# A change to a kernel

A Trainium2 kernel in Tile. Each change is traced through the code before it is run; then its result is given, and at the end why.

## The inputs

From the reference program:

~~~python
D_MODEL = 1024
BATCH = 1
SEQ = 256
DEPTH = 4
N_MIXERS = 3
N_HEADS = 16
HEAD_DIM = 64
ATTN_SCALE = HEAD_DIM ** -0.5
BLOCK = 128
NUM_BUCKETS = 32
MAX_DISTANCE = 2048
RMS_EPS = 1e-6
NEG_INF = -1e30
FORCE_SCORE = 1e9
DIL_CONFIGS = ((128, 1), (512, 4), (2048, 16))
N_DIL = len(DIL_CONFIGS)
A_IN = N_DIL * 3 * N_HEADS * HEAD_DIM
B_KV_HEADS = 2
B_WINDOW = 128
B_IN = (N_HEADS + 2 * B_KV_HEADS) * HEAD_DIM
C_KV_HEADS = 2
CMP_BLOCK = 32
CMP_STRIDE = 16
SEL_BLOCK = 64
N_SELECT = 16
C_WINDOW = 512
CMP_HIDDEN = 256
C_IN = N_HEADS * HEAD_DIM + 6 * C_KV_HEADS * HEAD_DIM + 3 * N_HEADS
D_FF = 2816
CONV_WIDTH = 3
N_A = (DEPTH + 2) // 3
N_B = (DEPTH + 1) // 3
N_C = DEPTH // 3
kernel_name = 'hybrid_dilated_sink_nsa_trunk'
_drawn_inputs = setup_inputs
def setup_inputs(seed: int = 0) -> dict:
    key = jax.random.key(seed)
    ks = jax.random.split(key, 17)
    HQ = N_HEADS * HEAD_DIM
    def nrm(k, shape, scale):
        return jax.random.normal(k, shape, jnp.float32) * scale
    return {
        'x': nrm(ks[0], (BATCH, SEQ, D_MODEL), 1.0),
        'rel_table': nrm(ks[1], (NUM_BUCKETS, N_HEADS), 0.3),
        'norm_gains': 1.0 + nrm(ks[2], (DEPTH, 4, D_MODEL), 0.05),
        'a_w_in': nrm(ks[3], (N_A, D_MODEL, A_IN), D_MODEL ** -0.5),
        'a_w_o': nrm(ks[4], (N_A, HQ, D_MODEL), HQ ** -0.5),
        'b_w_in': nrm(ks[5], (N_B, D_MODEL, B_IN), D_MODEL ** -0.5),
        'b_sinks': nrm(ks[6], (N_B, N_HEADS), 0.5),
        'b_w_o': nrm(ks[7], (N_B, HQ, D_MODEL), HQ ** -0.5),
        'c_w_in': nrm(ks[8], (N_C, D_MODEL, C_IN), D_MODEL ** -0.5),
        'c_cmp_pos': nrm(ks[9], (N_C, 2, CMP_BLOCK, HEAD_DIM), 0.1),
        'c_cmp_w1': nrm(ks[10], (N_C, 2, CMP_BLOCK * HEAD_DIM, CMP_HIDDEN), (CMP_BLOCK * HEAD_DIM) ** -0.5),
        'c_cmp_w2': nrm(ks[11], (N_C, 2, CMP_HIDDEN, HEAD_DIM), CMP_HIDDEN ** -0.5),
        'c_w_o': nrm(ks[12], (N_C, HQ, D_MODEL), HQ ** -0.5),
        'ffn_w_up': nrm(ks[13], (DEPTH, D_MODEL, 2 * D_FF), D_MODEL ** -0.5),
        'ffn_conv_w': nrm(ks[14], (DEPTH, CONV_WIDTH, 2 * D_FF), 0.5),
        'ffn_conv_b': nrm(ks[15], (DEPTH, 2 * D_FF), 0.01),
        'ffn_w_down': nrm(ks[16], (DEPTH, D_FF, D_MODEL), D_FF ** -0.5),
    }
def setup_inputs(seed=0):
    import zlib
    import numpy as np
    out = dict(_drawn_inputs(seed))
    spreads = {}
    factors = {'ffn_conv_b': 3.01}
    for name, (base, spread) in spreads.items():
        noise = np.random.default_rng([zlib.crc32(name.encode()), seed]).standard_normal(out[name].shape)
        drawn = base * np.exp(spread * noise) if base else spread * noise
        out[name] = __import__('jax').numpy.asarray(drawn.astype(out[name].dtype))
    for name, factor in factors.items():
        out[name] = (out[name] * factor).astype(out[name].dtype)
    return out
~~~

## The kernel

This version passes the check below. Parts that the changes do not touch are left out, as marked.

~~~python
import math
from contextlib import ExitStack
import numpy as np
import concourse.bass as bass
import concourse.tile as tile
from concourse import mybir
from concourse.masks import make_identity
F32 = mybir.dt.float32
F32R = mybir.dt.float32r
BF16 = mybir.dt.bfloat16
AF = mybir.ActivationFunctionType
ALU = mybir.AluOpType
AX = mybir.AxisListType
PSUM = bass.MemoryType.PSUM
DRAM = bass.MemoryType.DRAM
P = 128
D = 1024
KB = D // P
S = 256
H = 16
HD = 64
NPAIR = H // 2
DEPTH = 4
N_MIXERS = 3
D_FF = 2816
NFF = D_FF // P
NUM_BUCKETS = 32
MAX_DISTANCE = 2048
EPS = 1e-6
BIG = 1e30
DILATIONS = ((128, 1), (512, 4), (2048, 16))
ROW_B, ROW_C, NROW = 1024, 1408, 1792
SCALE = 0.125
UNIT = 1024
U = 1
EVERY = 1
HOLD = 8
AHEAD = 8
ACT_LAG = 3
ROWS = [slice(0, 64), slice(64, P)]
TILES = [slice(0, P), slice(P, S)]
TURNS = [slice(0, S, 2), slice(1, S, 2)]
WBUFS = 6
TUNED = {'DUPM': 'pool', 'EVC2': '0', 'EVC3': '0', 'CS': 'gg', 'CM': '13', 'BM': '13', 'FREE': '0', 'EVB1': '0', 'EVB4': '0', 'EVC1': '0', 'EVC4': '0', 'EVF': '0', 'BS': 'gv', 'AS': 'vv', 'AEV': '3', 'TAIL': '2', 'CH1': '1', 'CR4': '0', 'CR6': '0', 'BR4': '0', 'BR6': '1', 'XF': '5', 'XA': '4', 'XB': '4', 'XC': '2', 'PFH': '1', 'WARM': '0', 'RG': 'V', 'ORD': '1', 'E1': '3', 'G1': '1', 'X1': '1', 'GATE': 'G', 'CH0': '0', 'CW0': '9', 'CW1': '9', 'PB': '6', 'PTB': '3', 'VHB': '0', 'VHC': '0', 'BPO': '4', 'CPO': '4', 'BLAG': '1', 'CLAG': '1', 'FDB': 'v', 'FDC': 'v', 'FD': 'v', 'FDL': 'v', 'QB': '5', 'VB': '3', 'PA': '6', 'BA': '2', 'AO': '0', 'AQ': '3', 'AV': '0'}
XF = int(TUNED.get("XF", "3"))
XA = int(TUNED.get("XA", "3"))
XB = int(TUNED.get("XB", "3"))
XC = int(TUNED.get("XC", "2"))
def EV(x):
    return int(TUNED.get("EV" + x, "0" if x == "F" else "1"))
BB = int(TUNED.get("BB", "4"))
FREE = int(TUNED.get("FREE", "1"))
TAIL = int(TUNED.get("TAIL", "2"))
ORD = int(TUNED.get("ORD", "1"))
GATE = TUNED.get("GATE", "D")
PB = int(TUNED.get("PB", "8"))
PTB = int(TUNED.get("PTB", "2"))
VB = int(TUNED.get("VB", "3"))
QBUFS = int(TUNED.get("QB", "6"))
def opt(name, default):
    return TUNED.get(name, default)
MIXER = [i % N_MIXERS for i in range(DEPTH)]
def unit_cols(w, cols):
    return w[:, cols].reshape(KB, P, -1).transpose(1, 0, 2).reshape(P, -1)
def tok_units(w):
    n = w.shape[1]
    k = UNIT // n
    blocks = w.reshape(KB, P, n).transpose(1, 0, 2)
    return [blocks[:, i : i + k].reshape(P, -1) for i in range(0, KB, k)]
def a_units(w_in, w_o):
    HQ = H * HD
    out = []
    def qk(hp):
        for g in range(3):
            for i in range(2):
                c0 = (g * 3 + i) * HQ + hp * P
                out.append(unit_cols(w_in, slice(c0, c0 + P)))
    def v(hp, groups):
        for g in groups:
            c0 = (g * 3 + 2) * HQ + hp * P
            both = w_in[:, c0 : c0 + 2 * P].reshape(KB, P, 2 * P).transpose(1, 0, 2)
            for half in range(2):
                out.append(both[:, 4 * half : 4 * half + 4].reshape(P, -1))
    for hp in (0, 2, 4):
        v(hp, (0,))
    for hp in range(NPAIR):
        qk(hp)
        if hp in (0, 2, 4):
            v(hp, (1, 2))
    v(NPAIR - 2, range(3))
    out += [w_o[k * P : (k + 1) * P] for k in range(KB)]
    return out
def pair_cols(r):
    return np.concatenate([np.arange(r * HD, (r + 1) * HD), np.arange((8 + r) * HD, (9 + r) * HD)])
def b_units(w_in, w_o):
    HQ = H * HD
    out = tok_units(w_in[:, np.concatenate([pair_cols(r) for r in range(4)])])
    out += tok_units(w_in[:, HQ : HQ + 2 * P])
    out += [unit_cols(w_in, pair_cols(r)) for r in range(4, NPAIR)]
    out += [w_o[pair_cols(r)] for r in range(NPAIR)]
    return out
def c_units(w_in, w1, w_o):
    HQ = H * HD
# ... lines 104 to 110 left out
    for i in range(2):
        blocks = w1[i].reshape(16, P, 256)
        for c in range(4):
            out.append(blocks[4 * c : 4 * c + 4].transpose(1, 0, 2).reshape(P, -1))
    out += [unit_cols(w_in, pair_cols(r)) for r in range(4, NPAIR)]
    out += [w_o[pair_cols(r)] for r in range(NPAIR)]
    return out
def ff_units(w_up, w_down):
    out = tok_units(np.concatenate([w_up[:, c : c + P] for c in (0, D_FF, P, D_FF + P)], 1))
    out += tok_units(np.concatenate([w_up[:, c : c + P] for c in (2 * P, D_FF + 2 * P)], 1))
    for i in range(3, NFF):
        out.append(unit_cols(w_up, slice(i * P, (i + 1) * P)))
        out.append(unit_cols(w_up, slice(D_FF + i * P, D_FF + (i + 1) * P)))
    out += [w_down[k * P : (k + 1) * P] for k in range(NFF)]
    return out
def pack_weights(t, layers):
    units = []
    for i in layers:
        j = i // N_MIXERS
        if MIXER[i] == 0:
            units += a_units(t["a_w_in"][j], t["a_w_o"][j])
        elif MIXER[i] == 1:
            units += b_units(t["b_w_in"][j], t["b_w_o"][j])
        else:
            units += c_units(t["c_w_in"][j], t["c_cmp_w1"][j], t["c_w_o"][j])
        units += ff_units(t["ffn_w_up"][i], t["ffn_w_down"][i])
    if len(units) % U:
        units.append(np.zeros_like(units[0]))
    n = len(units) // U
    packed = np.empty((n, P, U, UNIT), np.float32)
    for k, u in enumerate(units):
        packed[k // U, :, k % U] = u
    return packed.reshape(n, P, U * UNIT)
def pack_conv(conv_w, conv_b):
    both = np.concatenate([conv_w, conv_b[:, None]], 1)
    return both.reshape(DEPTH, 4, 2, NFF, P).transpose(0, 4, 3, 2, 1).reshape(DEPTH, P, NFF * 8)
def t5_bucket(d):
    max_exact = NUM_BUCKETS // 2
    df = np.maximum(d, 1).astype(np.float32)
    large = max_exact + (
        np.log(df / np.float32(max_exact)) / np.float32(math.log(MAX_DISTANCE / max_exact)) * np.float32(NUM_BUCKETS - max_exact)
    ).astype(np.int32)
    large = np.minimum(large, NUM_BUCKETS - 1)
    return np.where(d < max_exact, d, large)
def shape_constants():
# ... lines 156 to 174 left out
    slot = (np.arange(P)[:, None] // 16 == np.arange(8)[None]).astype(np.float32)
    return onehot, np.concatenate([mask_c, any_c, slot], 1).copy()
def halves(first, end):
    cut = max(first, end - 2)
    return [(k, h) for k in range(first, cut) for h in range(2)] + [(k, h) for h in range(2) for k in range(cut, end)]
class Trunk:
    def __init__(self, ctx, tc, ins, out, layers):
        self.tc, self.nc, self.ctx, self.ins, self.out, self.layers = tc, tc.nc, ctx, ins, out, layers
        nc = self.nc
        def pool(name, bufs=1, space=None):
            kw = {} if space is None else {"space": space}
            return ctx.enter_context(tc.tile_pool(name=name, bufs=bufs, **kw))
        self.const = pool("const")
        self.work = pool("work")
        self.small = pool("small", 6)
        self.wpool = pool("weights")
        self.dram = pool("scratch", 1, DRAM)
        self.psum = pool("psum", 1, PSUM)
        self.unit = 0
        self.behind = []
        self.marks = []
        self.att_layer = None
        self.pool_every = 0
        self.vhi = 0
    def ps_mm(self, name):
        return self.psum.tile([P, 512], F32, tag="mm", bufs=2, name=name)
    def ps_one(self, name):
        return self.psum2.tile([P, 512], F32, tag="one", bufs=2, name=name)
    def ps_big(self, name):
        return self.psum2.tile([P, 2, 512], F32, tag="big", bufs=1, name=name)
    def ps_tr(self, name):
        return self.psum.tile([P, 512], F32, tag="tr", bufs=2, name=name)
    def ps_ot(self, name):
        return self.psum.tile([P, 512], F32, tag="ot", bufs=2, name=name)
    def ps_y(self, t, name):
        if t == 1 and self.two_banks:
            y = self.ps_big(f"y1_{name}")
            return [y[:, i] for i in range(2)]
        return [(self.ps_mm, self.ps_one)[t](f"y{t}_{i}_{name}") for i in range(2)]
    def split(self, hi, lo, src, engine=None, vh=False):
        if vh:
            self.nc.vector.tensor_copy(hi, src)
        else:
            self.nc.scalar.activation(hi, src, AF.Copy)
        (engine or self.nc.vector).tensor_tensor(lo, src, hi.bitcast(F32), op=ALU.subtract)
    def load(self, c):
        raw = self.wpool.tile([P, U * UNIT], F32, tag="raw", bufs=4, name=f"raw{c}")
        self.nc.sync.dma_start(raw, self.ins["weights"][c])
        return raw
    def next_unit(self, pool=None):
        nc = self.nc
        u = self.unit
        if u in self.at_unit:
            self.at_unit.pop(u)()
        self.unit += 1
        c, j = divmod(u, U)
        if j == 0:
            self.raw = self.ahead.pop(0) if self.ahead else self.load(c)
        pool, bufs = pool or (self.wpool, WBUFS)
        hi = pool.tile([P, UNIT], F32R, tag="wh", bufs=bufs, name=f"wh{u}")
        lo = pool.tile([P, UNIT], F32R, tag="wl", bufs=bufs, name=f"wl{u}")
        with ExitStack() as ctx:
            self.behind = [x for x in self.behind if u < x[0] + x[2]]
            for first, others, _ in self.behind:
                if u >= first:
                    for ins in others:
                        ctx.enter_context(self.tc.issue_after(ins))
            gp = self.pool_every and u % self.pool_every == 0
            vh = self.vhi and u % self.vhi == 0
            self.split(hi, lo, self.raw[:, j * UNIT : (j + 1) * UNIT], nc.gpsimd if gp else None, vh)
        return hi, lo
    def mm3(self, out, lhs, rhs, start, stop):
        lh, ll = lhs
        rh, rl = rhs
        mm = self.nc.tensor.matmul
        mm(out, lh, rh, start=start, stop=False)
        mm(out, lh, rl, start=False, stop=False)
        return mm(out, ll, rh, start=False, stop=stop)
    def setup(self):
        nc, ins = self.nc, self.ins
        self.h = [self.const.tile([P, D], F32, name=f"h{t}") for t in range(2)]
# ... lines 256 to 258 left out
        self.att_begin(self.layers[0])
        place = (self.att, "v", VB) if MIXER[self.layers[0]] == 0 else (self.att, "gain", 2)
        gain = self.gain(self.layers[0], 0, place, nc.sync)
        self.ahead = [self.load(0), self.load(1)]
        if int(TUNED.get("X1", "1")):
            self.ahead += [self.load(2), self.load(3)]
            nc.sync.dma_start(self.h[1], ins["x"][P:])
        else:
            nc.sync.dma_start(self.h[1], ins["x"][P:])
            self.ahead += [self.load(2), self.load(3)]
        self.ident = self.const.tile([P, P], F32, name="ident")
        make_identity(nc, self.ident)
        self.neg_half = self.const.tile([P, 1], F32, name="neg_half")
        nc.gpsimd.memset(self.neg_half, -0.5)
        return gain
    def bias_setup(self):
        nc, ins = self.nc, self.ins
        if self.rows is not None:
            return
        self.rows = self.dram.tile([H, NROW], F32, name="rows")
        with self.tc.tile_pool(name="setup", bufs=1) as sp:
            onehot = sp.tile([64, NROW], F32, name="onehot")
            nc.sync.dma_start(onehot, ins["onehot"])
            table = sp.tile([64, 32], F32, name="table")
            nc.gpsimd.memset(table, 1.0)
            nc.sync.dma_start(table[:NUM_BUCKETS, :H], ins["rel_table"])
            rows = sp.tile([H, NROW], F32, name="rows_sb")
# ... lines 286 to 290 left out
            nc.sync.dma_start(self.rows, rows)
    def toeplitz(self, dst, head, first, *dims):
        base = self.rows[0:1, 0:1]
        dims = dims or ([1, P], [1, dst.shape[-1]])
        src = bass.AP(base.tensor, base.offset + head * NROW + first, [list(x) for x in dims])
        self.nc.sync.dma_start(dst, src)
    def rstd(self, ms, name):
        nc = self.nc
        v = self.small.tile([P, 1], F32, tag="v", name=f"v_{name}")
        nc.vector.tensor_scalar(v, ms[:, 0:1], ms[:, 1:2], EPS, op0=ALU.add, op1=ALU.add)
        r = self.small.tile([P, 1], F32, tag="r", name=f"r_{name}")
        self.p_last = nc.gpsimd.tensor_tensor(r, v, self.neg_half, op=ALU.pow)
        return r
    def gain(self, layer, n, place, queue=None):
        pool, tag, bufs = place
        g = pool.tile([P, D], F32, tag=tag, bufs=bufs, name=f"gain{layer}_{n}")
        row = self.ins["norm_gains"][layer, n : n + 1]
        (queue or self.nc.gpsimd).dma_start(g, bass.AP(row.tensor, row.offset, [[0, P], [1, D]]))
        return g
    def square(self, ms, i, x, name):
        junk = self.work.tile([P, 512], BF16, tag="junk", bufs=1, name=f"junk_{name}_{i}")
        return self.nc.scalar.activation(junk, x, AF.Square, scale=D**-0.5, accum_out=ms[:, i : i + 1])
    def post_norm(self, t, y, g, name):
        nc = self.nc
        ms = self.small.tile([P, 2], F32, tag="ms", name=f"ms_{name}")
        z = self.work.tile([P, 2, 512], F32, tag="z", bufs=2, name=f"z_{name}")
        def gained(i):
            nc.vector.tensor_tensor(z[:, i], y[i], g[:, i * 512 : (i + 1) * 512], op=ALU.mult)
# ... lines 319 to 326 left out
    def pre_norm(self, t, g, name):
        nc = self.nc
        ms = self.small.tile([P, 2], F32, tag="ms", name=f"ms_{name}")
        for i in range(2):
            square = self.square(ms, i, self.h[t][:, i * 512 : (i + 1) * 512], name)
        z = self.work.tile([P, D], F32, tag="z", bufs=2, name=f"z_{name}")
        r = self.rstd(ms, name)
        for i in range(2):
            sl = slice(i * 512, (i + 1) * 512)
            last = nc.vector.scalar_tensor_tensor(z[:, sl], in0=self.h[t][:, sl], scalar=r, in1=g[:, sl], op0=ALU.mult, op1=ALU.mult)
        self.last = (square, last)
        return z
    def transpose_in(self, t, z, yT, name):
# ... lines 340 to 350 left out
        if t == 1:
            self.behind.append((self.unit, [hi.ins, lo.ins], AHEAD))
    def new_yT(self, name):
        return [self.work.tile([P, KB, S], F32R, tag=f"yT{i}", bufs=1, name=f"yT{i}_{name}") for i in range(2)]
    def proj(self, out, yT, unit):
        hi, lo = (u.rearrange("p (k n) -> p k n", k=KB) for u in unit)
        for k in range(KB):
            last = self.mm3(out, (hi[:, k], lo[:, k]), (yT[0][:, k], yT[1][:, k]), k == 0, k == KB - 1)
        return last
    def proj_tok(self, toks, out, yT, units, nk=4):
        for u, unit in enumerate(units):
            hi, lo = (w.rearrange("p (k n) -> p k n", k=nk) for w in unit)
            for k in range(nk):
                kb = u * nk + k
                x = [y[:, kb, toks] for y in yT]
                last = self.mm3(out, x, (hi[:, k], lo[:, k]), kb == 0, kb == len(units) * nk - 1)
        return last
    def early(self, yT, outs, late, more):
# ... lines 369 to 371 left out
        for t in range(2):
# ... lines 373 to 375 left out
            tok = self.work.tile([P, 512], F32, tag="z", bufs=2, name=f"tok{self.unit}_{t}")
            nc.scalar.activation(tok, both[t], AF.Copy)
            last = self.proj_tok(TILES[t], more[:, t * S : (t + 1) * S], yT, units[4:])
            with self.tc.issue_after(last.ins):
                for n in range(4):
                    nc.tensor.transpose(outs[n][:, t * P : (t + 1) * P], tok[:, n * P : (n + 1) * P], self.ident)
    def turn(self, more, n, after):
        nc = self.nc
        tok = self.work.tile([P, 512], F32, tag="z", bufs=2, name=f"tok{self.unit}")
        tok = tok[:, : 2 * n * P].rearrange("p (t n) -> p t n", t=2)
        nc.scalar.activation(tok, more.rearrange("p (t n) -> p t n", t=2)[:, :, : n * P], AF.Copy)
        out = self.ps_tr(f"turn{self.unit}")
        with self.tc.issue_after(after.ins):
            for t in range(2):
                for j in range(n):
                    nc.tensor.transpose(out[:, j * S + t * P : j * S + (t + 1) * P], tok[:, t, j * P : (j + 1) * P], self.ident)
        return out
    def rows_mm(self, y, xT, unit, half, start, stop):
        sl = slice(half * 512, half * 512 + 512)
        return self.mm3(y[half], xT, (unit[0][:, sl], unit[1][:, sl]), start, stop)
    @staticmethod
    def backwards(x):
        ap = [list(a) for a in x.ap]
        return bass.AP(x.tensor, x.offset + ap[-1][1] - 1, ap[:-1] + [[-1, ap[-1][1]]])
    def stats(self, n, name):
        return [self.small.tile([P, n], F32, tag=f"{w}{n}", bufs=6, name=f"{w}_{name}") for w in ("nm", "den")]
    def exps(self, p, s, bias, st, c, floor=BIG):
        nc = self.nc
        nm, den = (x[:, c : c + 1] for x in st)
        nc.vector.tensor_tensor_reduce(p, s, self.backwards(bias), -SCALE, floor, ALU.add, ALU.min, nm)
        self.marks.append(nc.scalar.activation(p, p, AF.Exp, bias=nm, scale=-1.0, accum_out=den))
    def later(self, mark, n=1):
        self.behind.append((self.unit, [mark.ins], n))
    def scale(self, p, rden, c, more=None, how="v"):
        if how == "a":
            assert more is None
            self.nc.scalar.activation(p, p, AF.Copy, scale=rden[:, c : c + 1])
            return
        eng = self.nc.gpsimd if how == "g" else self.nc.vector
        if more is None:
            eng.tensor_scalar(p, p, rden[:, c : c + 1], None, op0=ALU.mult)
        else:
            eng.tensor_scalar(p, p, rden[:, c : c + 1], more, op0=ALU.mult, op1=ALU.mult)
    def p_transposed(self, parts, name):
        nc = self.nc
        ps = self.ps_tr(f"pT_{name}")
        for i, x in enumerate(parts):
            nc.tensor.transpose(ps[:, i * P : (i + 1) * P], x, self.ident)
        n = len(parts) * P
        pt = self.att.tile([P, 2, self.pt_cols], F32R, tag="pt", bufs=self.pt_bufs, name=f"pt_{name}")
        self.split(pt[:, 0, :n], pt[:, 1, :n], ps[:, :n])
        return pt
    def pv(self, out, v, parts, name, start, stop):
        mm = self.nc.tensor.matmul
# ... lines 430 to 435 left out
        for i, x in enumerate((parts[2], parts[0], parts[1])):
            self.nc.tensor.transpose(ps[:, i * P : (i + 1) * P], x, self.ident)
        pt = self.pts[self.n_pt % len(self.pts)]
        self.n_pt += 1
        self.split(pt[0][:, P:], pt[1][:, P:], ps[:, : 3 * P])
        for kt in range(2):
            sl = slice(0, S) if kt else slice(S, 2 * S)
            for i in range(2):
                mm(out[:, 0], v[kt], pt[i][:, sl], start=start and kt == 0 and i == 0, stop=stop and kt == 1 and i == 1)
    def fold(self, o, a, ps, name, how):
        nc = self.nc
        me, other = ROWS[a], ROWS[1 - a]
        if self.padded:
            tmp = self.att.tile([P, S], F32, tag="tmp", bufs=2, name=f"tmp_{name}")
# ... lines 450 to 455 left out
        tmp = self.att.tile([P, 2, S], F32, tag="tmp", bufs=int(opt("TB", "1")), name=f"tmp_{name}")
# ... lines 457 to 463 left out
    def att_begin(self, L):
        if L == self.att_layer:
            return
        self.att_layer = L
        self.pt_cols = (4 if MIXER[L] == 0 else 3) * P
        self.p_bufs = (int(opt("PA", "6")), PB, 4)[MIXER[L]]
        self.pt_bufs = PTB if MIXER[L] == 1 else 2
        self.att_ctx = ExitStack()
        self.att = self.att_ctx.enter_context(self.tc.tile_pool(name="att", bufs=1))
        self.oT = [self.att.tile([P, NPAIR, S], F32R, name=f"oT{i}") for i in range(2)]
        self.padded = MIXER[L] and opt("PAD" + "ABC"[MIXER[L]], "1") == "1"
        if self.padded:
            self.pts = [[self.att.tile([P, 2 * S], F32R, name=f"pt{n}_{i}") for i in range(2)] for n in range(self.pt_bufs)]
# ... lines 477 to 480 left out
        self.s_last = None
        self.first = []
    def p_tiles(self, shapes, name):
        return [self.att.tile([P, *x], F32, tag=f"p{i}", bufs=self.p_bufs, name=f"p{i}_{name}") for i, x in enumerate(shapes)]
    def o_done(self, hp, o, turned=False):
        out = [x[:, hp] for x in self.oT]
        if turned:
            out = [x.rearrange("p (m t) -> p t m", t=2) for x in out]
            o = o.rearrange("p (t m) -> p t m", t=2)
        self.split(*out, o)
    def out_proj(self, name, more, gains=False):
        pool = self.att_ctx.enter_context(self.tc.tile_pool(name="more", bufs=1))
        if gains:
            self.prefetch(pool)
        units = []
        y = [None, None]
        def fetch(n):
            while len(units) < n:
                units.append(self.next_unit((pool, more) if len(units) >= NPAIR - more else None))
        self.fetch = fetch
        def part(t, k, half):
            if y[t] is None:
                y[t] = self.ps_y(t, name)
            x = [o[:, k, t * P : (t + 1) * P] for o in self.oT]
            return self.rows_mm(y[t], x, units[k], half, k == 0, k == NPAIR - 1)
        return part, y
    def out_early(self, part, k):
        for half in range(2):
            part(0, k, half)
    def out_done(self, part, y, done, finish):
        for k in range(NPAIR - HOLD):
            for half in range(2):
                part(1, k, half)
        for k, half in halves(done, NPAIR):
            last = part(0, k, half)
        finish(0, y)
        for k, half in halves(NPAIR - HOLD, NPAIR):
            with ExitStack() as ctx:
                if k >= FREE:
                    ctx.enter_context(self.tc.issue_after(self.turned.ins if k >= NPAIR - TAIL else last.ins))
                part(1, k, half)
        finish(1, y)
        self.att_ctx.close()
    def stacked(self, ps):
        nc = self.nc
        x = self.qks[self.n_qk % len(self.qks)]
        self.n_qk += 1
        for a in range(2):
# ... lines 529 to 536 left out
    def mixer_a(self, yT, L, finish, late):
        nc = self.nc
        self.att_begin(L)
        att = self.att
        qkt, vt = {}, {}
        def proj_qk(hp):
            for g in range(3):
                ps = (self.ps_tr if hp == g == 0 else self.ps_mm)(f"qk{L}_{hp}_{g}")
                for i in range(2):
                    self.proj(ps[:, i * S : (i + 1) * S], yT, self.next_unit())
                qkt[hp, g] = self.stacked(ps)
        def proj_v(jobs, late=None, then=None):
            units = [[self.next_unit() for _ in range(2)] for _ in jobs]
            tiles = [(self.ps_mm, self.ps_mm, self.ps_ot if late else self.ps_mm)[i](f"v{L}_{hp}_{g}") for i, (hp, g) in enumerate(jobs)]
            if late:
                for t in range(2):
                    if t == 1:
                        late()
                    for i in range(len(jobs)):
                        self.proj_tok(TILES[t], tiles[i][:, t * S : (t + 1) * S], yT, units[i])
            for i, (hp, g) in enumerate(jobs):
# ... lines 558 to 560 left out
                v = att.tile([P, 8, P], F32R, tag="v" if g else "v0", bufs=VB if g else 3, name=f"vt{L}_{hp}_{g}")
# ... lines 562 to 566 left out
        def attend_s(hp):
            for a in range(2):
                name = f"{L}_{hp}_{a}"
                head = 2 * hp + a
                ps = [att.tile([P, 4, P], F32, tag="p", bufs=self.p_bufs, name=f"p{name}_{t}") for t in range(2)]
                nm, den = self.stats(2, name)
                for t in range(2):
                    bias = att.tile([P, 4 * P], F32, tag="bias", bufs=int(opt("BA", "3")), name=f"bias{name}_{t}")
# ... lines 575 to 587 left out
                    p, mn = ps[t], nm[:, t : t + 1]
                    nc.vector.tensor_tensor_reduce(p, s[:, :, 0], self.backwards(bias), -SCALE, BIG, ALU.add, ALU.min, mn)
                    self.marks.append(nc.scalar.activation(p, p, AF.Exp, bias=mn, scale=-1.0, accum_out=den[:, t : t + 1]))
                nc.vector.reciprocal(den, den)
                for t in range(2):
                    self.scale(ps[t], den, t, None, opt("AS", "vv")[t])
                probs[hp, a] = ps
        def pv_near(hp, a, ps):
            p = probs[hp, a]
            pt = self.p_transposed([p[t][:, k] for k in range(2) for t in range(2)], f"{L}_{hp}_{a}_0")
            c = 2 * (hp % 2) + a
            v = [vt[hp, 0][:, 4 * k + c] for k in range(2)]
            pt = pt.rearrange("p h (k t m) -> p h k t m", k=2, t=2)
            nc.tensor.matmul(ps, v[0], pt[:, :, 0], start=True, stop=False)
            nc.tensor.matmul(ps[:, :, :, 64:], v[1], pt[:, :, 1, :, 64:], start=False, stop=False)
        def pv_far(hp, a, ps):
            p = probs.pop((hp, a))
            pt = self.p_transposed([p[t][:, 2 + g] for g in range(2) for t in range(2)], f"{L}_{hp}_{a}_1")
            c = 2 * (hp % 2) + a
            for g in range(2):
                for t in range(2):
                    x = pt[:, :, (2 * g + t) * P : (2 * g + t + 1) * P]
                    nc.tensor.matmul(ps[:, :, t], vt[hp, 1 + g][:, 4 * t + c], x, start=False, stop=g == t == 1)
        def out_tile(hp, a):
            return self.ps_ot(f"ot{L}_{hp}_{a}").rearrange("p (h t m) -> p h t m", h=2, t=2)
        def folded(hp, ots, how):
            o = att.tile([P, S], F32, tag="o", bufs=1, name=f"o{L}_{hp}")
            for a in range(2):
                self.fold(o[ROWS[a]], a, ots[a].rearrange("p h t m -> p h (t m)"), f"{L}_{hp}_{a}", how)
            self.o_done(hp, o, True)
        def attend_pv(hp, how):
            ots = []
            for a in range(2):
                ps = out_tile(hp, a)
                pv_near(hp, a, ps)
                pv_far(hp, a, ps)
                ots.append(ps)
            folded(hp, ots, how)
        proj_v([(hp, 0) for hp in (0, 2, 4)], late)
        self.bias_setup()
        qk_ctx = ExitStack()
        qkp = qk_ctx.enter_context(self.tc.tile_pool(name="qk", bufs=1))
        self.qks = [qkp.tile([P, 2, 3, S], F32R, name=f"qk{i}") for i in range(QBUFS)]
# ... lines 631 to 636 left out
        proj_qk(0)
        for hp in range(NPAIR - 2):
            attend_s(hp)
            if hp == 0:
# ... lines 641 to 643 left out
            if hp + 1 in (2, 4):
                proj_v([(hp + 1, 1), (hp + 1, 2)])
        hp = NPAIR - 2
        attend_s(hp)
        self.pool_every = int(opt("AQ", "0"))
# ... lines 649 to 652 left out
        def then(g):
            for a in range(2):
                if g == 0:
                    pv_near(hp, a, ots[a])
                if g == 2:
                    pv_far(hp, a, ots[a])
        proj_v([(hp, g) for g in range(3)], None, then)
        qk_ctx.close()
        self.pool_every = int(opt("AO", "0"))
        part, y = self.out_proj(f"o{L}", XA, True)
        for k in range(4):
            self.later(self.marks[-3 + k // 2])
            self.fetch(k + 1)
        folded(hp, ots, fd)
        attend_pv(hp + 1, opt("FDL", "v"))
        self.later(self.marks[-1], NPAIR + 4)
        self.fetch(NPAIR)
        for k in range(NPAIR - 1):
            with ExitStack() as ctx:
                if k >= 2:
                    ctx.enter_context(self.tc.issue_after(self.s_last.ins))
                self.out_early(part, k)
        self.pool_every = 0
        self.out_done(part, y, NPAIR - 1, finish)
    def proj_pair(self, yT, r, q, then=None):
        ps = (self.ps_tr if then else self.ps_mm)(f"q{self.unit}")
        for i in range(2):
            last = self.proj(ps[:, i * S : (i + 1) * S], yT, self.next_unit())
            if then and i == 0:
                then(last)
        self.q_done(q, r, ps)
    def q_done(self, q, r, ps):
        for a in range(2):
            me, other = ROWS[a], ROWS[1 - a]
            src = ps[me].rearrange("p (r s) -> p r s", r=2)
            self.nc.scalar.activation(q[me, r : r + 2, a], src, AF.Copy)
            self.nc.vector.tensor_tensor(q[other, r : r + 2, a], src, q[me, r : r + 2, a].bitcast(F32), op=ALU.subtract)
    def k_done(self, kd, kl, ps):
        nc = self.nc
        src = ps.rearrange("p (i s) -> p i s", s=S)
        for a in range(2):
            for half in range(2):
                nc.scalar.activation(kd[ROWS[half], :, a], src[ROWS[a]], AF.Copy)
            me = ROWS[a]
            nc.gpsimd.memset(kl[ROWS[1 - a], :, a].bitcast(F32), 0.0)
            nc.vector.tensor_tensor(kl[me, :, a], src[me], kd[me, :, a].bitcast(F32), op=ALU.subtract)
    def mm_s(self, out, q, k, start, stop):
        with ExitStack() as ctx:
            if self.s_last is not None and ORD:
                ctx.enter_context(self.tc.issue_after(self.s_last.ins))
            self.s_last = self.nc.tensor.matmul(out, q, k, start=start, stop=stop)
    def qk(self, out, q, k, kl):
        self.mm_s(out, q, k, True, False)
        self.mm_s(out, q, kl, False, True)
    def ps_s(self, one, name):
        return [(self.ps_one if one else self.ps_mm)(f"s{name}_{i}") for i in range(2)]
    def early_q(self, yT, q, late, more):
        tiles = [self.ps_mm(f"q{self.unit}_{r}") for r in range(2)]
        self.early(yT, [x[:, i * S : (i + 1) * S] for x in tiles for i in range(2)], late, more)
        for r in range(2):
            self.q_done(q, 2 * r, tiles[r])
    def pairs(self, yT, q, attend_s, attend_pv, L, finish, hook=None):
        part, y, done = None, None, 0
        self.n_out = 0
        self.marks = []
        for r in range(NPAIR):
            with ExitStack() as ctx:
                if r == 0:
                    for x in self.first:
                        ctx.enter_context(self.tc.issue_after(x.ins))
                attend_s(r)
            X = "BC"[MIXER[L] - 1]
            G = lambda k, d: int(TUNED.get(X + k, d))
            if r == 0:
                if MIXER[L] == 2:
                    self.pool_every = EV("C3")
            for c in range(2):
                if hook and r == G(f"H{c}", c):
                    hook[0](c)
                if hook and r == G(f"W{c}", c):
                    hook[1](c)
            if r == 0 and MIXER[L] == 2:
                self.proj_pair(yT, 4, q)
            if r == 0:
                self.proj_pair(yT, 6, q)
            if r == G("PO", 4):
                self.pool_every = EV("C4" if MIXER[L] == 2 else "B4")
                self.vhi = int(TUNED.get("VH" + X, "0"))
                part, y = self.out_proj(f"o{L}", XB if MIXER[L] == 1 else XC)
                per = len(self.marks) // (r + 1)
            if part:
                want = NPAIR if r == NPAIR - 1 else min(NPAIR, r + 1)
                while self.n_out < want:
                    self.later(self.marks[-1 - per if self.n_out <= r else -1])
                    self.n_out += 1
                    self.fetch(self.n_out)
            if r >= 1:
                attend_pv(r - 1)
            while part and done < r - G("LAG", 1):
                self.out_early(part, done)
                done += 1
        attend_pv(NPAIR - 1)
        self.later(self.marks[-1], 4)
        self.pool_every = self.vhi = 0
        self.out_done(part, y, done, finish)
    def mixer_b(self, yT, L, finish, late):
        nc, ins = self.nc, self.ins
        self.att_begin(L)
        att = self.att
        sink = att.tile([P, H], F32, name="sink")
        row = ins["b_sinks"][L // N_MIXERS : L // N_MIXERS + 1]
        nc.sync.dma_start(sink, bass.AP(row.tensor, row.offset, [[0, P], [1, H]]))
        nsink = att.tile([P, H], F32, name="nsink")
        nc.scalar.activation(nsink, sink, AF.Copy, scale=-1.0)
        q = att.tile([P, NPAIR, 2, S], F32R, name="q")
# ... lines 768 to 771 left out
        kd, kl = (att.tile([P, 1, 2, S], F32R, name=x) for x in ("kd", "kl"))
        self.proj_pair(yT, 4, q, lambda last: self.k_done(kd, kl, self.turn(more, 1, last)[:, :S]))
        v = att.tile([P, 4, P], F32R, name="v")
# ... lines 775 to 778 left out
        def attend_s(r):
# ... lines 780 to 782 left out
            for a in range(2):
                head = r + 8 * a
                bias = att.tile([P, 1, S], F32, tag="bias", bufs=BB, name=f"bias{name}_{a}")
# ... lines 786 to 794 left out
            e = self.small.tile([P, 4], F32, tag="e", bufs=4, name=f"e_{name}")
# ... lines 796 to 809 left out
        def attend_pv(r):
            o = att.tile([P, S], F32, tag="o", bufs=1, name=f"o{L}_{r}")
            for a in range(2):
                name = f"{L}_{r}_{a}"
                pp = probs.pop((r, a))
                ps = self.ps_ot(f"ot{name}").rearrange("p (h q) -> p h q", h=2)
                parts = [pp[0][:, 0], pp[1][:, 0, :P], pp[1][:, 0, P:]]
                self.pv(ps, [v[:, 2 * k + a] for k in range(2)], parts, name, True, True)
                self.fold(o[ROWS[a]], a, ps, name, opt("FDB", "p"))
            self.o_done(r, o)
        self.pairs(yT, q, attend_s, attend_pv, L, finish)
    def compress(self, att, ps, L, kc, vc, slot):
        nc, ins = self.nc, self.ins
        posT = att.tile([P, 2, 32], F32, name="posT")
        nc.sync.dma_start(posT, ins["cmp_pos"])
        w2 = att.tile([P, 2, 2, P], F32, name="w2")
        nc.sync.dma_start(w2, ins["cmp_w2"])
        cT = att.tile([P, 2, S + 32], F32, name="cT")
        nc.gpsimd.memset(cT[:, :, S:], 0.0)
        nc.scalar.activation(cT[:, :, :S], ps.rearrange("p (a b) -> p a b", a=2), AF.Copy)
        hid = att.tile([32, 2, 256], F32, name="hid")
        for i in range(2):
            xf = att.tile([P, 16, 2, 16], F32, tag="xf", bufs=1, name=f"xf{i}")
# ... lines 833 to 840 left out
            xs = [att.tile([P, 16, 32], F32R, tag=f"xs{j}", bufs=2, name=f"xs{i}_{j}") for j in range(2)]
# ... lines 842 to 854 left out
        hidT = att.tile([P, 2, 32], F32, name="hidT")
        if "T" in GATE: self.first = [nc.vector.tensor_copy(hidT.rearrange("p a b -> p (a b)"), ps[:, :64]), g1]
        else: self.first = [nc.scalar.activation(hidT.rearrange("p a b -> p (a b)"), ps[:, :64], AF.Copy)]
        hidV = att.tile([P, 2, 4, 32], F32, name="hidV")
        for k in range(2):
# ... lines 860 to 862 left out
        if "D" in GATE:
            self.first.append(last)
        if "G" in GATE:
            self.first = [g1]
        if "V" in GATE:
            self.first = [last]
        ps = self.ps_ot(f"cmp{L}")
        for k in range(2):
# ... lines 871 to 878 left out
        vhl = att.tile([P, P], F32R, name="vhl")
# ... lines 880 to 882 left out
    def mixer_c(self, yT, L, finish, late):
        nc, ins = self.nc, self.ins
        self.att_begin(L)
        att = self.att
        self.cst = att.tile([P, 280], F32, name="cst")
        nc.gpsimd.dma_start(self.cst, ins["masks"])
        slot = self.cst[:, 272:280]
        kc = [att.tile([P, 2, 32], F32R, name=f"kc{i}") for i in range(2)]
        for x in kc:
            nc.gpsimd.memset(x.bitcast(F32), 0.0)
        vc = att.tile([P, 8, P], F32R, name="vc")
        q = att.tile([P, NPAIR, 2, S], F32R, name="q")
# ... lines 895 to 898 left out
        v = att.tile([P, 8, P], F32R, name="v")
# ... lines 900 to 907 left out
        kd, kl = (att.tile([P, 2, 2, S], F32R, name=x) for x in ("kd", "kl"))
# ... lines 909 to 911 left out
        gT = self.work.tile([P, D], F32, tag="z", bufs=2, name="gT")[:, :S]
# ... lines 913 to 916 left out
        gate = att.tile([P, 2, 3 * H], F32, name="gate")
        nc.vector.tensor_scalar(gate, ps[:, :S].rearrange("p (t n) -> p t n", t=2)[:, :, : 3 * H], 0.5, 0.5, op0=ALU.mult, op1=ALU.add)
        self.pool_every = EV("C2")
        with self.tc.tile_pool(name="cmp", bufs=1) as cp:
            self.compress(cp, cc, L, kc, vc, slot)
        flats, pcs, probs = {}, {}, {}
        def compressed(c):
            lT = self.work.tile([P, D], F32, tag="z", bufs=2, name=f"lT{c}")[:, :S]
# ... lines 925 to 934 left out
            n = att.tile([P, 2, 8, 16], F32, tag="nc", bufs=1, name=f"nc{c}")
# ... lines 936 to 938 left out
            m = self.small.tile([P, 16], F32, tag="m16", bufs=2, name=f"mc{c}")
            nc.vector.tensor_reduce(m, n16, axis=AX.X, op=ALU.min)
            mb = bass.AP(m.tensor, m.offset, [list(m.ap[0]), [1, 16], [0, 16]])
            nc.vector.tensor_tensor(n16, n16, mb, op=ALU.subtract)
            nc.scalar.activation(flat, flat, AF.Exp, scale=-1.0)
            den = self.small.tile([P, 16], F32, tag="d16", bufs=2, name=f"dc{c}")
# ... lines 945 to 955 left out
        def weights(c):
            flat = flats.pop(c)
            ps = getattr(self, "ps_" + TUNED.get("PC", "tr"))(f"pc{L}_{c}")
            for t in range(2):
                nc.tensor.transpose(ps[:, t * P : (t + 1) * P], flat[:, t * P : (t + 1) * P], self.ident)
            pc = att.tile([P, 2, S], F32R, tag="pc", bufs=2, name=f"pc{c}")
            self.split(pc[:, 0], pc[:, 1], ps[:, :S])
            pcs[c] = pc
        def attend_s(r):
            for a in range(2):
                name = f"{L}_{r}_{a}"
                head = r + 8 * a
                bias = att.tile([P, 1, S], F32, tag="bias", bufs=BB, name=f"bias{name}")
# ... lines 969 to 979 left out
                CS = TUNED.get("CS", "vv")
                if "g" in CS:
                    gsel = gate[:, :, H + head : H + head + 1]
                    gsel = bass.AP(gsel.tensor, gsel.offset, [list(gsel.ap[0]), [3 * H, 2], [H, 2]])
                    rg = self.small.tile([P, 4], F32, tag="rg", bufs=4, name=f"rg_{name}")
                    (nc.gpsimd if "G" in TUNED.get("RG", "V") else nc.vector).tensor_tensor(rg.rearrange("p (t b) -> p t b", t=2), st[1].rearrange("p (t b) -> p t b", t=2), gsel, op=ALU.mult)
# ... lines 986 to 996 left out
        def attend_pv(r):
            o = att.tile([P, S], F32, tag="o", bufs=1, name=f"o{L}_{r}")
            for a in range(2):
                name = f"{L}_{r}_{a}"
                pp = probs.pop((r, a))
                ps = self.ps_ot(f"ot{name}").rearrange("p (h q) -> p h q", h=2)
                n = 2 * (r % 4) + a
                for br in range(2):
                    parts = [pp[0][:, br], pp[1][:, br, :P], pp[1][:, br, P:]]
                    self.pv(ps, [v[:, 4 * k + 2 * br + a] for k in range(2)], parts, f"{name}_{br}", br == 0, False)
                if r // 4 not in pcs:
                    weights(r // 4)
                pc = pcs[r // 4]
                if self.padded:
                    for i in range(2):
                        nc.tensor.matmul(ps[:, 0], vc[:, n], pc[:, i], start=False, stop=i == 1)
                else:
                    nc.tensor.matmul(ps, vc[:, n], pc, start=False, stop=True)
                self.fold(o[ROWS[a]], a, ps, name, opt("FDC", "p"))
            self.o_done(r, o)
        self.pairs(yT, q, attend_s, attend_pv, L, finish, (compressed, weights))
    def ffn(self, yT, L, finish, late):
        nc = self.nc
        with self.tc.tile_pool(name="ffn", bufs=1) as fp:
            cw = fp.tile([P, NFF, 2, 4], F32, name="cw")
            nc.sync.dma_start(cw, self.ins["conv"][L])
            act = [fp.tile([P, NFF, S], F32R, name=f"act{i}") for i in range(2)]
            def activate(i, ps):
                c = fp.tile([P, 2, S], F32, tag="c", bufs=2, name=f"c{L}_{i}")
# ... lines 1026 to 1034 left out
                g = fp.tile([P, S], F32, tag="g", bufs=2, name=f"g{L}_{i}")
# ... lines 1036 to 1054 left out
            y = [self.ps_y(t, f"ff{L}") for t in range(2)]
            def part(t, k, unit, half):
                x = [a[:, k, t * P : (t + 1) * P] for a in act]
                return self.rows_mm(y[t], x, unit, half, k == 0, k == NFF - 1)
# ... lines 1059 to 1073 left out
    def run(self):
# ... lines 1075 to 1077 left out
        def enter(t, L, n):
            if t == 0:
                state["yT"] = self.new_yT(f"{L}_{n}")
            z = self.pre_norm(t, gains[L, n], f"pre{L}_{n}_{t}")
            if t == 0:
                self.transpose_in(0, z, state["yT"], f"{L}_{n}_0")
            return z
        first = self.layers[0]
# ... lines 1086 to 1093 left out
        for n, L in enumerate(self.layers):
            for sub in range(2):
                yT, zs, was = state["yT"], z, name
                def late():
                    self.transpose_in(1, zs[1], yT, f"{was}_1")
                def prefetch(pool):
                    place = (pool, "gain", 2)
                    gains[L, 1 + 2 * sub] = self.gain(L, 1 + 2 * sub, place)
                    if nxt:
                        gains[nxt] = self.gain(*nxt, place)
# ... lines 1104 to 1107 left out
                def finish(t, y):
                    self.post_norm(t, y[t], gains[L, 1 + 2 * sub], f"post{L}_{sub}_{t}")
                    self.turned = None
                    if nxt:
                        z.append(enter(t, *nxt))
                        if t == 0:
                            self.behind.append((self.unit + (4 if sub else 2), [x.ins for x in self.last], AHEAD))
                    else:
                        nc.sync.dma_start(self.out[0, t * P : (t + 1) * P], self.h[t])
                self.two_banks = sub == 0 and MIXER[L] == 0
                with self.tc.tile_pool(name=f"psum{L}_{sub}", bufs=1, space=PSUM) as self.psum2:
# ... lines 1119 to 1124 left out
def trunk_kernel(tc, ins, out, layers=tuple(range(DEPTH))):
    with ExitStack() as ctx:
        Trunk(ctx, tc, ins, out, layers).run()
# ... lines 1128 to 1144 left out
def kernel(**inputs):
# ... lines 1146 to 1150 left out
    for name, a in lay_out(inputs).items():
        a = np.ascontiguousarray(a)
        arrays[f"in_{name}_dram"] = a
        aps[name] = nc.dram_tensor(f"in_{name}_dram", a.shape, mybir.dt.from_np(a.dtype), kind="ExternalInput").ap()
    out = nc.dram_tensor("out_0_dram", (1, S, D), F32, kind="ExternalOutput").ap()
# ... lines 1156 to 1160 left out
~~~

## The check

Each version is built for the chip and then run in the instruction-level simulator with its race detector on. The run must end, and the outputs must be finite and agree with the reference within bounds. A version can fail by a data race, a semaphore race, a deadlock, NaN or inf, wrong values, a read of memory that it has not written, or a refusal by the build. The simulator fills memory that was never written with NaN and refuses most reads of bytes that still belong to an earlier tile. Tile gives a tile its slot at its first write; tiles of one tag take their slots in the order in which the code first writes them, while other ready work may be reordered; a deadlock over slots is found when the kernel is built.

## Change 1, to the kernel above

~~~diff
--- before.py
+++ after.py
@@ -37,6 +37,7 @@
 HOLD = 8
 AHEAD = 8
 ACT_LAG = 3
+RAW = 4
 ROWS = [slice(0, 64), slice(64, P)]
 TILES = [slice(0, P), slice(P, S)]
 TURNS = [slice(0, S, 2), slice(1, S, 2)]
@@ -193,6 +194,7 @@
         self.unit = 0
         self.behind = []
         self.marks = []
+        self.bounds = {}
         self.att_layer = None
         self.pool_every = 0
         self.vhi = 0
@@ -218,7 +220,7 @@
             self.nc.scalar.activation(hi, src, AF.Copy)
         (engine or self.nc.vector).tensor_tensor(lo, src, hi.bitcast(F32), op=ALU.subtract)
     def load(self, c):
-        raw = self.wpool.tile([P, U * UNIT], F32, tag="raw", bufs=4, name=f"raw{c}")
+        raw = self.wpool.tile([P, U * UNIT], F32, tag="raw", bufs=RAW, name=f"raw{c}")
         self.nc.sync.dma_start(raw, self.ins["weights"][c])
         return raw
     def next_unit(self, pool=None):
@@ -228,17 +230,19 @@
             self.at_unit.pop(u)()
         self.unit += 1
         c, j = divmod(u, U)
-        if j == 0:
-            self.raw = self.ahead.pop(0) if self.ahead else self.load(c)
+        self.behind = [x for x in self.behind if u < x[0] + x[2]]
+        self.bounds[u] = [ins for first, others, _ in self.behind if u >= first for ins in others]
+        with ExitStack() as ctx:
+            for ins in self.bounds.pop(u - RAW, ()):
+                ctx.enter_context(self.tc.issue_after(ins))
+            if j == 0:
+                self.raw = self.ahead.pop(0) if self.ahead else self.load(c)
         pool, bufs = pool or (self.wpool, WBUFS)
         hi = pool.tile([P, UNIT], F32R, tag="wh", bufs=bufs, name=f"wh{u}")
         lo = pool.tile([P, UNIT], F32R, tag="wl", bufs=bufs, name=f"wl{u}")
         with ExitStack() as ctx:
-            self.behind = [x for x in self.behind if u < x[0] + x[2]]
-            for first, others, _ in self.behind:
-                if u >= first:
-                    for ins in others:
-                        ctx.enter_context(self.tc.issue_after(ins))
+            for ins in self.bounds[u]:
+                ctx.enter_context(self.tc.issue_after(ins))
             gp = self.pool_every and u % self.pool_every == 0
             vh = self.vhi and u % self.vhi == 0
             self.split(hi, lo, self.raw[:, j * UNIT : (j + 1) * UNIT], nc.gpsimd if gp else None, vh)
@@ -660,13 +664,12 @@
         qk_ctx.close()
         self.pool_every = int(opt("AO", "0"))
         part, y = self.out_proj(f"o{L}", XA, True)
-        for k in range(4):
-            self.later(self.marks[-3 + k // 2])
+        for k in range(NPAIR):
+            self.later(self.marks[-4 + k // 2])
             self.fetch(k + 1)
         folded(hp, ots, fd)
         attend_pv(hp + 1, opt("FDL", "v"))
-        self.later(self.marks[-1], NPAIR + 4)
-        self.fetch(NPAIR)
+        self.later(self.marks[-1], 4)
         for k in range(NPAIR - 1):
             with ExitStack() as ctx:
                 if k >= 2:
@@ -715,6 +718,7 @@
         part, y, done = None, None, 0
         self.n_out = 0
         self.marks = []
+        per = 4 if MIXER[L] == 1 else 8
         for r in range(NPAIR):
             with ExitStack() as ctx:
                 if r == 0:
@@ -735,20 +739,17 @@
                 self.proj_pair(yT, 4, q)
             if r == 0:
                 self.proj_pair(yT, 6, q)
-            if r == G("PO", 4):
+            if r == 1:
                 self.pool_every = EV("C4" if MIXER[L] == 2 else "B4")
                 self.vhi = int(TUNED.get("VH" + X, "0"))
                 part, y = self.out_proj(f"o{L}", XB if MIXER[L] == 1 else XC)
-                per = len(self.marks) // (r + 1)
-            if part:
-                want = NPAIR if r == NPAIR - 1 else min(NPAIR, r + 1)
-                while self.n_out < want:
-                    self.later(self.marks[-1 - per if self.n_out <= r else -1])
-                    self.n_out += 1
-                    self.fetch(self.n_out)
+            while part and self.n_out < min(NPAIR, 2 * r):
+                self.later(self.marks[-1 - per])
+                self.n_out += 1
+                self.fetch(self.n_out)
             if r >= 1:
                 attend_pv(r - 1)
-            while part and done < r - G("LAG", 1):
+            while r >= G("PO", 4) and done < r - G("LAG", 1):
                 self.out_early(part, done)
                 done += 1
         attend_pv(NPAIR - 1)
~~~

### Trace

1. The diff, hunk by hunk.
   - A constant `RAW = 4` is added.
   - `self.bounds = {}` is added in `__init__`.
   - `load` takes `bufs=RAW` for tag `raw`.
   - `next_unit` filters `self.behind` before the load, stores the live bounds under `u`, wraps the load in the bounds of unit `u - RAW`, and wraps the split in `self.bounds[u]`.
   - `mixer_a` fetches all eight output-projection units before `folded` and `attend_pv`, with marks `-4 + k // 2`; the closing `later` has window 4 instead of `NPAIR + 4`.
   - `pairs` fixes `per` at 4 or 8, opens `out_proj` at `r == 1`, fetches up to `2 * r` units, and gates `out_early` by `r >= G("PO", 4)`.
   - The tags touched are `raw`, `wh`, `wl` in `wpool` and `wh`, `wl` in `more`.

2. `next_unit`, names and first trips. `U = 1`, so `c = u`, `j = 0`. Units 0 to 3 come from `self.ahead`; `bounds.pop(-4..-1, ())` gives the empty tuple, so no context is entered there. At u = 4 the load is real and `bounds.pop(0)` finds the list written at u = 0. At u = 100 it pops 96. `self.bounds[u]` is written a few lines before the split reads it, and is popped only four units later. No KeyError is possible.

3. Does filtering `behind` earlier change which bounds hold? Only `self.load` lies between the new place and the old one, and it traces one DMA without touching `behind`. The `at_unit` callback still runs before both. The split therefore gets the same list as before.

4. What does the context around the load do? The entries in `behind` are ScalarE and VectorE instructions: marks are `nc.scalar.activation`, `self.last` is a square and a `scalar_tensor_tensor`, and `hi.ins`, `lo.ins` come from `transpose_in`, whose body is partly left out. The load is on `nc.sync`. An `issue_after` block draws edges only for instructions traced on the named instruction's engine, so the load gets no edge from these. Data safety does not rest on that edge: the raw slot's reuse is tracked through the readers of the earlier raw tile. Fact: this hunk adds no dependency that could close a cycle.

5. Raw slots. Load u needs a slot freed by an earlier load's tile, whose readers are the two split instructions of its unit, traced earlier. Could an SP queue jam with bias DMAs behind a load? The load of unit u waits on a split that is bound to a mark; that mark needs bias DMAs from `toeplitz`. At r = 1 the mark is from r = 0, and `attend_s(1)` has already been traced before the fetch, so every bias involved precedes the load in code. Following the code's order satisfies all these edges, so the slot order itself demands no cycle.

6. `pairs`, the marks. `exps` appends one mark per call. In mixer C the printed `rg` is `[P, 4]` per head and `st[1]` is rearranged to the same size, which points to 4 marks per a, 8 per r. In mixer B `e` is `[P, 4]` per r, pointing to 4. The bodies of `attend_s` are partly left out. At r = 1, B has 8 marks and `marks[-5]` is index 3; C has 16 and `marks[-9]` is index 7, both the last of r = 0. `compressed` shows its `AF.Exp` without appending. A mark is always an instruction already traced, so a different one would shift ordering, not values.

7. `pairs`, fetch counts. r = 1: `out_proj` runs, then 2 units. r = 2: 4. r = 3: 6. r = 4: 8. Later trips fetch none. At r = 4 `out_early` runs for done = 0, 1, 2, with `units` of length 8. At r = 7 it has reached done = 6. `out_done` then does `halves(6, 8)` for t = 0 and all eight for t = 1. Every index is filled, and `start` is still `k == 0`, `stop` still `k == NPAIR - 1`. `part` is set before `out_early` can run because 4 exceeds 1.

8. Does unit numbering still match `pack_weights`? In B `proj_pair` 4 precedes `pairs` and 6 happens at r = 0; in C both happen at r = 0. All come before the fetch at r = 1, so the packed order of `pair_cols(4..7)` and then `w_o` is preserved. In A the same eight units follow `proj_v`, and no unit is taken between. Attention uses no weight units after r = 0, so moving the fetch changes no number, nor the order of any `at_unit` callback relative to units (their bodies are in `run`, left out).

9. Weight slots, `WBUFS` 6. In B, units 0 to 3 use `wpool` and 4 to 7 use the four `more` slots; in C, 0 to 5 fill all six `wpool` slots and 6, 7 the two in `more`. In A it is 4 and 4. Could C's sixth unit block forever? The holders it displaces are earlier units (`proj_pair` 4 and 6 take four), whose matmuls were traced at r = 0 or before. These eight are then held until `out_done`, and no other `next_unit` comes before it. FFN units follow and wait on readers traced earlier.

10. Pool order. `more` now opens at r = 1, before `attend_pv(0)` first asks `self.att` for `o`, `tmp`, and in C `pc`. Is a new tag in an outer pool a conflict with an inner pool already open? Mixer A opens `qk` inside `att` and only then asks `att` for `p` and `bias` in `attend_s`, and both get addresses, so such requests are served. The pools alive together are the same as at the old r = 4, and the `cmp` pool closed earlier by its `with`. The SBUF peak does not grow from this.

11. Mixer A. `more` opens after `qk_ctx.close()` as before. Units 4 to 7 are written earlier, possibly over `qk` bytes; release of those tiles depends on score matmuls traced before. Marks run -4, -4, -3, -3, -2, -2, -1, -1, four marks per pair being visible in `attend_s`. The later instructions in `folded` and `attend_pv` use `att` and PSUM tags, none held by the fetched units. The last `later` covers four FFN units rather than eight; these are NoSync edges, so dropping them loses a scheduling preference, not a data wait.

12. Engines and hazards. No new compute instruction or operand appears; splits stay on ScalarE and VectorE because `EVB4`, `EVC4` and `VHB`, `VHC` are '0' and `AO` is '0'. The PSUM tiles of `ps_y` are still first written at r = 4. The Trainium skill's warning about same-engine read-after-write needing a wait is met by Tile's own tracking.

13. Weighing. The riskiest new accesses are the early writes of `w_o` units into `wpool` and `more` at r = 1 to 4, and for A before `attend_pv`; the closing fact is that all prior readers of those slots are traced earlier and `fetch` preserves the order. What remains open is hidden code in `run` and scheduling pressure over slots. The forecast is a pass.

Verdict before the run: it passes the check (chance of passing: 84 in 100).

### Result

The version passed the check.

## Why change 1 passed

A near version deadlocked:

~~~text
DeadlockException: Deadlock detected!
Tile bias1_5_0_6577 (needed by I-6578, InstDMACopy from kernel.py::300) is waiting for a slot of tag 'bias' of pool 'att' (bufs=4); all of that tag's slots are held by bias1_3_0_6405, bias1_3_1_6417, bias1_4_0_6491, bias1_4_1_6503.
Tile s1_3_0_6403 (needed by I-6409, InstMatmult from kernel.py::706) is waiting for a slot of tag 'mm' of pool 'psum' (bufs=2); all of that tag's slots are held by y0_0_o1_6393, y0_1_o1_6394.
Tile raw166_6984 (needed by I-6985, InstDMACopy from kernel.py::224) is waiting for a slot of tag 'raw' of pool 'weights' (bufs=4); all of that tag's slots are held by raw162_6524, raw163_6530, raw164_6972, raw165_6978.
[cut]
~~~

From that version to this one:

~~~diff
--- before.py
+++ after.py
@@ -750,5 +750,5 @@
             if r >= 1:
                 attend_pv(r - 1)
-            while part and done < r - G("LAG", 1):
+            while r >= G("PO", 4) and done < r - G("LAG", 1):
                 self.out_early(part, done)
                 done += 1
~~~

The easiest place to break is the `mm` tag of `psum`, which has `bufs=2`. The first `out_early` call runs `part(0, k, half)`, and `ps_y` takes both slots for `y0_0_o1` and `y0_1_o1`. They stay held until `finish(0, y)` in `out_done`, after pair 7 has been accumulated.

Change 1 creates `part` at `r == 1`. With the near version's `while part and done < r - G("LAG", 1)`, the first call comes at r = 2. Its message then shows `s1_3_0` waiting for an `mm` slot held by those two tiles. Those accumulators need pair 3's output, which needs that score tile, so the wait closes on itself. The full `bias` and `raw` tags are likely work queued behind it.

The passing line `while r >= G("PO", 4)` delays the first `out_early` to r = 4, after `attend_s(4)`. The kernel before the change was protected because `part` was None until `r == G("PO", 4)`. The first write of y0 therefore keeps its old place while the weight fetches move earlier.

Which PSUM tag later scores use is decided in left-out lines of `attend_s`; they likely switch to `ps_one`. The deciding rule, a slot held until its tile's last use, comes from the message and the code. The near version got no program, so nothing reached a chip.

The trace in hindsight. The forecast was right. Step 7 found that the new gate puts the first `out_early` at r = 4, and step 12 recorded that `ps_y` tiles "are still first written at r = 4". Neither said why that matters: y0 takes both `mm` slots, which score tiles still need at r = 3.

Step 3 is false in "Only `self.load` lies between": the choice of `pool, bufs` and two `pool.tile` calls lie there too, though none touches `behind`. Step 12 is too wide in "first written at r = 4": that holds for y0 in mixers B and C, while `part(1, ...)` is called only in `out_done`, so y1 is first written after the loop.

Step 13 named the weight slots as the riskiest access and missed `mm`. Step 6 rested the count of four or eight marks on partly left-out `attend_s`. The pass settles the doubts about slot pressure and hidden `run` code for this build.

To carry over. When a change creates an accumulator's helper earlier in a loop, check the trip on which its PSUM tiles are first written, and whether tiles of the same tag are still needed before the accumulator can be released.
